# A change to a kernel

A Trainium2 kernel in raw Bass. Each change is traced through the code before it is run; then its result is given, and at the end why.

## The inputs

From the reference program:

~~~python
D_MODEL = 1024
BATCH = 1
SEQ = 1024
DEPTH = 1
DEC_BATCH = 8
DEC_SEQ = 16
PAST_LEN = 256
CHUNK = 64
Q_BLOCK = 128
SB_HEADS = 8
SB_HEAD_DIM = 64
SB_WIDTH = SB_HEADS * SB_HEAD_DIM
HG_HEADS = 4
HG_HEAD_DIM = 128
HG_WIDTH = HG_HEADS * HG_HEAD_DIM
MIX_WIDTH = SB_WIDTH + HG_WIDTH
IN_COLS = 3 * SB_WIDTH + 4 * HG_WIDTH
SPLITS = [SB_WIDTH, 2 * SB_WIDTH, 3 * SB_WIDTH, 3 * SB_WIDTH + HG_WIDTH,
          3 * SB_WIDTH + 2 * HG_WIDTH, 3 * SB_WIDTH + 3 * HG_WIDTH]
N_MEM = 256
MEM_HEADS = 4
MEM_HEAD_DIM = 128
MEM_WIDTH = MEM_HEADS * MEM_HEAD_DIM
D_FF = 4 * D_MODEL
EPS = 1e-6
kernel_name = 'hybrid_sb_hgrn2_stream_encoder'
_drawn_inputs = setup_inputs
def setup_inputs(seed: int = 0) -> dict:
    key = jax.random.key(seed)
    ks = jax.random.split(key, 24)
    def nrm(k, shape, scale):
        return jax.random.normal(k, shape, jnp.float32) * scale
    def gain(k, shape):
        return 1.0 + 0.02 * jax.random.normal(k, shape, jnp.float32)
    return {
        'x_prompt': nrm(ks[0], (BATCH, SEQ, D_MODEL), 1.0),
        'x_sample': nrm(ks[1], (DEC_BATCH, DEC_SEQ, D_MODEL), 1.0),
        'mem_prompt': nrm(ks[2], (BATCH, N_MEM, D_MODEL), 1.0),
        'cache_sb_k': nrm(ks[3], (DEPTH, DEC_BATCH, PAST_LEN, SB_HEADS, SB_HEAD_DIM), 1.0),
        'cache_sb_v': nrm(ks[4], (DEPTH, DEC_BATCH, PAST_LEN, SB_HEADS, SB_HEAD_DIM), 1.0),
        'state_hgrn': nrm(ks[5], (DEPTH, DEC_BATCH, HG_HEADS, HG_HEAD_DIM, HG_HEAD_DIM), 0.3),
        'cache_mem_k': nrm(ks[6], (DEPTH, DEC_BATCH, N_MEM, MEM_HEADS, MEM_HEAD_DIM), 1.0),
        'cache_mem_v': nrm(ks[7], (DEPTH, DEC_BATCH, N_MEM, MEM_HEADS, MEM_HEAD_DIM), 1.0),
        'lb_logits': nrm(ks[8], (DEPTH, HG_WIDTH), 0.5),
        'norm_mix': gain(ks[9], (DEPTH, D_MODEL)),
        'w_in': nrm(ks[10], (DEPTH, D_MODEL, IN_COLS), D_MODEL ** -0.5),
        'sb_gain': gain(ks[11], (DEPTH, SB_WIDTH)),
        'hg_gain': gain(ks[12], (DEPTH, HG_HEADS, HG_HEAD_DIM)),
        'w_out': nrm(ks[13], (DEPTH, MIX_WIDTH, D_MODEL), MIX_WIDTH ** -0.5),
        'norm_mem_q': gain(ks[14], (DEPTH, D_MODEL)),
        'norm_mem_kv': gain(ks[15], (DEPTH, D_MODEL)),
        'w_mq': nrm(ks[16], (DEPTH, D_MODEL, MEM_WIDTH), D_MODEL ** -0.5),
        'w_mk': nrm(ks[17], (DEPTH, D_MODEL, MEM_WIDTH), D_MODEL ** -0.5),
        'w_mv': nrm(ks[18], (DEPTH, D_MODEL, MEM_WIDTH), D_MODEL ** -0.5),
        'w_mo': nrm(ks[19], (DEPTH, MEM_WIDTH, D_MODEL), MEM_WIDTH ** -0.5),
        'norm_ffn': gain(ks[20], (DEPTH, D_MODEL)),
        'w_ffn1': nrm(ks[21], (DEPTH, D_MODEL, D_FF), D_MODEL ** -0.5),
        'w_ffn2': nrm(ks[22], (DEPTH, D_FF, D_MODEL), D_FF ** -0.5),
        'norm_final': gain(ks[23], (D_MODEL,)),
    }
def setup_inputs(seed=0):
    import zlib
    import numpy as np
    out = dict(_drawn_inputs(seed))
    spreads = {}
    factors = {'sb_gain': 4.648,
     'hg_gain': 8.0,
     'norm_mem_q': 8.0,
     'norm_mem_kv': 2.87,
     'norm_ffn': 3.711,
     'norm_final': 2.904}
    for name, (base, spread) in spreads.items():
        noise = np.random.default_rng([zlib.crc32(name.encode()), seed]).standard_normal(out[name].shape)
        drawn = base * np.exp(spread * noise) if base else spread * noise
        out[name] = __import__('jax').numpy.asarray(drawn.astype(out[name].dtype))
    for name, factor in factors.items():
        out[name] = (out[name] * factor).astype(out[name].dtype)
    return out
~~~

## The kernel

This version passes the check below. Parts that the changes do not touch are left out, as marked.

~~~python
from contextlib import ExitStack
import concourse.bass as bass
from concourse import mybir
F32 = mybir.dt.float32
F32R = mybir.dt.float32r
U8 = mybir.dt.uint8
ALU = mybir.AluOpType
ACT = mybir.ActivationFunctionType
AX_X = mybir.AxisListType.X
P = 128
D = 1024
KB = D // P
# ... lines 13 to 20 left out
HD = 64
PAIRS = SBW // P
# ... lines 23 to 29 left out
KH = KB // 2
UNITS = DFF // (2 * P)
# ... lines 32 to 89 left out
def build(nc, a, o, stop=99):
    ctx = ExitStack()
    with ctx:
# ... lines 93 to 96 left out
        PS = ctx.enter_context(nc.psum_tensor("PS", [P, 8, 512], F32))
        cst = sb("cst", [P, C_END], where=ctx)
        ident = cst[:, C_ID:C_ID + P]
# ... lines 100 to 115 left out
        with ExitStack() as heads:
            g_N3 = sb("g_N3", [P, T], where=heads)
            g_N = [sb(f"g_N{i}", [P, T], where=heads) for i in range(3)] + [g_N3]
            with ExitStack() as ph:
# ... lines 120 to 132 left out
                s_tok = sb("s_tok", [P, 2 * P], where=ph)
# ... lines 134 to 194 left out
        ops = layout("ops", F32R,
                     *((row_at(r), f"{x}{i}", (KH, HT)) for x, rows in a_rows.items() for i, r in enumerate(rows)),
# ... lines 197 to 237 left out
        def cut_hi_unit(act, use, s):
            k, n = use
            act.wait_ge(landed[s % 2], n * 16 + 16)
            act.wait_ge(slot_free[s], k + 1)
            act.activation(w_hi[s][:], raw[s % 2][:], ACT.Copy).then_inc(cut_hi[s % 2], 1)
        def cut_lo_unit(dve, use, s):
            k, n = use
# ... lines 245 to 249 left out
        def wait_unit(pe, use, s):
            k, n = use
# ... lines 252 to 318 left out
        def first_act(act, n_mix):
# ... lines 320 to 323 left out
            cut_hi_unit(act, unit_sb(0, 0), 0)
# ... lines 325 to 327 left out
            cut_hi_unit(act, unit_sb(0, 1), 1)
# ... lines 329 to 331 left out
            cut_hi_unit(act, unit_sb(0, 2), 2)
# ... lines 333 to 338 left out
            for n, (s, g) in enumerate(first_q):
# ... lines 340 to 345 left out
                if g == 2 and s < 2:
                    cut_hi_unit(act, unit_sb(1, s), s)
# ... lines 348 to 413 left out
        def norm_act(act, n, between=lambda t: None):
            norm_square(act, n, 0)
            for t in range(n.tiles):
# ... lines 417 to 419 left out
                between(t)
# ... lines 421 to 450 left out
        def norm_dve(dve, n, between=lambda t: None):
            norm_mean(dve, n, 0)
            for t in range(n.tiles + 1):
# ... lines 454 to 459 left out
                between(t)
# ... lines 461 to 465 left out
        def norm_turn(pe, n, t):
            pe.wait_ge(N["xn"], n.base + t + 1)
            for half_ in range(2):
# ... lines 469 to 472 left out
                for k in range(4):
# ... lines 474 to 476 left out
                    last = pe.transpose(PS[:, norm_banks(n, t) + half_, k * P:(k + 1) * P], src, ident)
# ... lines 478 to 481 left out
        def project(pe, s, bank, ntok=T, group=TG):
# ... lines 483 to 493 left out
        def project_group(pe, s, use, g, index, bank, rotate, part=0, parts=1):
            if g == 0 and part == 0:
                wait_unit(pe, use, s)
# ... lines 497 to 509 left out
        def copy_group(act, s, use, g, index, bank, dst, scale, turned=False):
            if g == 2:
                projected(act, use, s)
# ... lines 513 to 515 left out
                out, x = (y.rearrange("p (t c) -> p t c", c=P) for y in (dst[:, g * TG:(g + 1) * TG], PS[:, bank, 0:TG]))
                act.activation(out[:, (g + 1) % 2:3:2, :], x[:, (g + 1) % 2:3:2, ::-1], ACT.Copy, scale=scale)
                act.activation(out[:, g % 2:3:2, :], x[:, g % 2:3:2, :], ACT.Copy, scale=scale).then_inc(gev, 1)
                return
            act.activation(dst[:, g * TG:(g + 1) * TG], PS[:, bank, 0:TG], ACT.Copy, scale=scale).then_inc(gev, 1)
        def projected(eng, use, s):
            eng.wait_ge(slot_free[s], use[0] + 2)
        def bank3(bank):
            return PS[:, bank:bank + 3, 0:TG]
        def as3(x):
            return x.rearrange("p (g c) -> p g c", g=3)
        dv_order, dv_chain = sem("dv_order"), []
        def in_order(dve):
            if not dv_chain:
                dv_chain.append(Order(dve, dv_order))
            return dv_chain[0]
        sb_z = sem("sb_z")
        sb_abs, sb_ex, sb_ln = sem("sb_abs"), sem("sb_ex"), sem("sb_ln")
        sb_arg = sem("sb_arg")
        sb_a = sem("sb_a")
        sb_tc, sb_te = sem("sb_tc"), sem("sb_te")
        sb_av = sem("sb_av")
        sb_o = sem("sb_o")
        sb_tk, sb_tn = sem("sb_tk"), sem("sb_tn")
        sb_prep = sem("sb_prep")
        sb_own = sem("sb_own")
        sb_cK, sb_cV = sem("sb_cK"), sem("sb_cV")
        sb_kst = sem("sb_kst")
        sb_vst = [sem(f"sb_vst{i}") for i in range(2)]
        sb_ost = sem("sb_ost")
        steps = []
        for i in (4, 0, 5, 1, 6, None, 2, 7, 3):
            steps += [(i, first, min(4, i + 1 - first)) for first in reversed(range(0, i + 1, 4))] \
                if i is not None else [None]
        US = steps.index(None)
        UP = len(steps)
        UT = UP * PAIRS
        EVACS = 10
        EXTRA = {1: "E", 2: "K", 3: "c0", 5: "c1"}
        chunk_of = {}
        for u in range(UT):
            p, v = divmod(u, UP)
            for what in (["V"] if v == 0 else []) + ([EXTRA[v]] if v in EXTRA else []) + ["a"]:
                chunk_of[what, u if what == "a" else p] = len(chunk_of)
        def step_of(u):
            return steps[u % UP]
        def keys_of(u):
            return step_of(u)[2] * P if step_of(u) else PAST + NQ
        def diagonal(u):
            return step_of(u) is None or step_of(u)[1] + step_of(u)[2] == step_of(u)[0] + 1
# ... lines 566 to 572 stand in the diff
            return s_E[u % 3][:, 0:2 * keys_of(u)]
        def weights_of(u):
            return flat_of(u).rearrange("p (h n) -> p h n", h=2)
        HALVES = (1, 2, 2, 1, 1, 1, 1, 2, 2, 1, 1, 2, 1)
        def fills(u):
            p, v = divmod(u, UP)
            if p == PAIRS - 1:
                return [(HG_ORDER[n // 6], n // 2 % 3, n % 2, 2) for n in range(max(0, 2 * v - 1), min(24, 2 * v + 1))]
            before = sum(HALVES[:v])
            return [(n // 6, n // 2 % 3, n % 2, 2) for n in range(before, before + HALVES[v])]
        def next_index(p, s):
            return 3 * p + 3 + s if p + 1 < PAIRS else hg_index(0, s)
        def next_use(p, s):
            return unit_sb(p + 1, s) if p + 1 < PAIRS else unit(0, s)
        def cuts(u):
            p, v = divmod(u, UP)
            if p == PAIRS - 1:
                use = {2: (0, 2), 4: (0, 3), 7: (0, 0), 8: (1, 1)}.get(v)
                return [(unit(*use), use[1])] if use else []
            if v == 1:
                return [(unit_sb(p + 1, 2), 2)]
            if v == 2 and p:
                return [(unit_sb(p + 1, 1), 1)]
            if v == 6 and p + 2 < PAIRS:
                return [(unit_sb(p + 2, 0), 0)]
            if p + 2 == PAIRS and v == 8:
                return [(unit(0, 1), 1)]
            return []
        def late_scores(u):
            return u < 2 or step_of(u + 2) is None
        def sb_pe(pe):
            def z(u):
                p, v = divmod(u, UP)
                q, k = s_q[p % 2], s_k[p % 2]
                if u >= 2:
                    pe.wait_ge(sb_arg, u - 1)
                if v == 0:
                    pe.wait_ge(gev, 9 * p + 6)
                if step_of(u):
                    i, first, n = step_of(u)
                    for hh in range(2):
                        rows = slice(HD * hh, HD * hh + HD)
                        last = pe.matmul(z_of(u)[:, hh, :], q[rows, i * P:(i + 1) * P],
                                         k[rows, first * P:(first + n) * P], start=True, stop=True)
                else:
                    pe.wait_ge(sb_prep, p + 1)
                    pe.wait_ge(sb_te, chunk_of["c1", p] + 1)
                    for s in range(NS):
                        j = s % 4
# ... lines 622 to 626 left out
            def transposes(u):
# ... lines 628 to 630 left out
                for hh in range(2):
                    for j in range(step_of(u)[2] if step_of(u) else 2):
                        last = pe.transpose(PS[:, 4 + hh, j * P:(j + 1) * P], e[:, hh, j * P:(j + 1) * P], ident)
                if not step_of(u):
                    pe.wait_ge(sb_own, u // UP + 1)
                    for g in range(2):
                        last = pe.transpose(PS[:, 4 + g, 2 * P:3 * P], s_own[:, g, :], ident)
                last.then_inc(sb_tc, 1)
            def eight(src, what, p):
                turned(what, p)
                for t in range(8):
                    last = pe.transpose(PS[:, 4 + t // 4, (t % 4) * P:(t % 4 + 1) * P], src(t), ident)
                last.then_inc(sb_tc, 1)
            def extra(u):
                p, v = divmod(u, UP)
                if v == 1:
                    turned("E", p)
                    pe.transpose(PS[:, 4, 0:P], s_k[p % 2][:, SEQ:T], ident)
                    pe.transpose(PS[:, 5, 0:P], s_v[:, SEQ:T], ident).then_inc(sb_tc, 1)
                if v == 2:
                    eight(lambda t: s_k[p % 2][:, t * P:(t + 1) * P], "K", p)
                if v in (3, 5):
                    g = (v - 3) // 2
                    pe.wait_ge(sb_cK, 32 * p + 16 * g + 16)
                    eight(lambda t: s_cK[:, t, :], f"c{g}", p)
            def av(u):
                p, v = divmod(u, UP)
                pe.wait_ge(sb_te, chunk_of["a", u] + 1)
                vt = s_vt[p % 2]
                if diagonal(u):
                    pe.wait_ge(sb_o, outs_before(u))
                if step_of(u):
                    i, first, n = step_of(u)
                    for j in range(n):
                        for hh in range(2):
                            last = pe.matmul(PS[HD * hh:HD * hh + HD, 6, 0:P],
                                             vt[:, first + j, HD * hh:HD * hh + HD],
                                             s_aT[:, hh, j * P:(j + 1) * P],
                                             start=diagonal(u) and j == 0, stop=first == 0 and j == n - 1)
                else:
                    pe.wait_ge(sb_cV, 16 * p + 16)
                    for g in range(2):
                        for kt in range(3):
                            for s in range(4):
                                v_ = s_cV[:, 8 * g + 2 * s + kt, :] if kt < 2 else vt[:, SMP, :]
                                last = pe.matmul(PS[32 * s:32 * s + 32, 6, (2 + g) * P:(3 + g) * P],
                                                 s_aT[:, g, kt * P + s * 32:kt * P + (s + 1) * 32], v_,
                                                 start=kt == 0, stop=kt == 2)
                last.then_inc(sb_av, 1)
# ... lines 680 to 686 stand in the diff
            for u in range(UT):
                p, v = divmod(u, UP)
                late = u + 2 < UT and late_scores(u)
                if u + 2 < UT and not late:
                    z(u + 2)
                ahead = late and u > 1
                if ahead:
                    s, g, part, parts = fills(u)[0]
                    project_group(pe, s, next_use(p, s), g, next_index(p, s), 7, 1, part, parts)
                if u:
                    av(u - 1)
                if ahead:
                    z(u + 2)
                if v == 0:
                    pe.wait_ge(gev, 9 * p + 9)
                    eight(lambda t: s_v[:, t * P:(t + 1) * P], "V", p)
                extra(u)
                for n, (s, g, part, parts) in enumerate(fills(u)):
                    if n == 1:
                        transposes(u)
                    if n or not ahead:
                        project_group(pe, s, next_use(p, s), g, next_index(p, s), 7, 1, part, parts)
                    if late and not ahead and n == 0:
                        z(u + 2)
                if len(fills(u)) < 2:
                    transposes(u)
                if v == US + 1:
                    sample_turn(p)
            av(UT - 1)
        def sb_act(act):
            def explog(u, between=None):
                e, f = weights_of(u), flat_of(u)
                act.wait_ge(sb_z, u + 1)
                if u >= 3:
                    act.wait_ge(sb_tc, chunk_of["a", u - 3] + 1)
                act.activation(e, z_of(u), ACT.Abs).then_inc(sb_abs, 1)
                act.wait_ge(sb_abs, u + 1)
                act.activation(f, f, ACT.Exp, scale=-1.0).then_inc(sb_ex, 1)
                if between is not None:
                    copy_next(between)
                act.wait_ge(sb_ex, u + 1)
                act.activation(f, f, ACT.Ln, bias=1.0).then_inc(sb_ln, 1)
            def weights(u):
                f = flat_of(u)
                act.wait_ge(sb_arg, u + 1)
                act.activation(f, f, ACT.Exp).then_inc(sb_a, 1)
            def copy_out(u):
                n = step_of(u)[2] if step_of(u) else 3
                act.wait_ge(sb_tc, chunk_of["a", u] + 1)
                act.wait_ge(sb_av, u)
                act.activation(s_aT[:, :, 0:n * P], PS[:, 4:6, 0:n * P], ACT.Copy).then_inc(sb_te, 1)
            def tokens(u):
                act.wait_ge(sb_av, u + 1)
                if u // UP:
                    act.wait_ge(sb_tn, u // UP)
                act.activation(s_tok[:], PS[:, 6, 2 * P:4 * P], ACT.Copy).then_inc(sb_tk, 1)
            def copy_values(p):
                act.wait_ge(sb_tc, chunk_of["V", p] + 1)
                if p >= 2:
                    act.wait_ge(sb_vst[p % 2], 32 * (p // 2))
                act.activation(s_vt[p % 2][:, 0:SMP, :].rearrange("p (b t) c -> p b (t c)", b=2), PS[:, 4:6, :],
                               ACT.Copy).then_inc(sb_te, 1)
            def copy_extra(u):
                p, v = divmod(u, UP)
                if v not in EXTRA:
                    return
                act.wait_ge(sb_tc, chunk_of[EXTRA[v], p] + 1)
                if v in (1, 2) and p:
                    act.wait_ge(sb_kst, 32 * p)
                if v == 1:
                    act.activation(s_kt[:, SMP, :], PS[:, 4, 0:P], ACT.Copy)
                    act.activation(s_vt[p % 2][:, SMP, :], PS[:, 5, 0:P], ACT.Copy).then_inc(sb_te, 1)
                elif v == 2:
                    act.activation(s_kt[:, 0:SMP, :].rearrange("p (b t) c -> p b (t c)", b=2), PS[:, 4:6, :],
                                   ACT.Copy).then_inc(sb_te, 1)
                else:
                    g = (v - 3) // 2
                    act.activation(s_KT[:, 4 * g:4 * g + 4, 0:PAST],
                                   PS[:, 4:6, :].rearrange("p b c -> p (b c)").rearrange("p (s k) -> p s k", k=PAST),
                                   ACT.Copy).then_inc(sb_te, 1)
            def copy_next(u):
                p = u // UP
                for s, g, part, parts in fills(u):
                    if part == parts - 1:
                        dst = (s_q[(p + 1) % 2], s_k[(p + 1) % 2], s_v)[s] if p + 1 < PAIRS else g_N[s]
                        copy_group(act, s, next_use(p, s), g, next_index(p, s), 7, dst, q_scale(s, p + 1 == PAIRS),
                                   turned=s == 2 and p + 1 == PAIRS)
            explog(0)
# ... lines 775 to 780 stand in the diff
                behind = u > 2 and late_scores(u - 1)
                if behind:
                    copy_next(u)
                inside = not step_of(u) and u // UP < PAIRS - 1
                if u + 2 < UT and not late:
                    explog(u + 2, u if inside else None)
                copy_extra(u)
                if u % UP == US + 1:
                    tokens(u - 1)
                if not behind and not inside:
                    copy_next(u)
# ... lines 792 to 799 stand in the diff
            od = in_order(dve)
            def exponent(u):
                n, e, z = keys_of(u), weights_of(u), z_of(u)
                w = P if step_of(u) else NQ
                tri, neg = (C_TRI, C_NEG) if step_of(u) else (C_TRI16, C_NEG16)
                def mask(c):
                    return cst[:, c:c + w].unsqueeze(1).broadcast_to([P, 2, w])
                dve.wait_ge(sb_ln, u + 1)
                od.then(dve.scalar_tensor_tensor(e, z, 0.0, e, ALU.max, ALU.add))
                if diagonal(u):
                    od.then(dve.tensor_tensor(e[:, :, n - w:n], e[:, :, n - w:n], mask(tri), ALU.mult))
                f = flat_of(u)
                od.then(dve.tensor_tensor_scan(f[:, ::-1], s_rst[:, 512 - n:512 + n], f[:, ::-1], 0.0,
                                               ALU.mult, ALU.add))
                if not diagonal(u):
                    for hh in range(2):
                        ins = dve.scalar_tensor_tensor(e[:, hh, :], z[:, hh, :], s_sum[:, hh:hh + 1], e[:, hh, :],
                                                       ALU.subtract, ALU.subtract)
                    ins.then_inc(sb_arg, 1)
                    return
                if step_of(u) and step_of(u)[1] > 0:
                    od.then(dve.tensor_copy(s_sum[:], e[:, :, 0]))
                od.then(dve.tensor_tensor(e, z, e, ALU.subtract))
                dve.tensor_tensor(e[:, :, n - w:n], e[:, :, n - w:n], mask(neg), ALU.add).then_inc(sb_arg, 1)
            def prepare(p):
                dve.wait_ge(gev, 9 * p + 6)
                if p:
                    dve.wait_ge(sb_z, UP * (p - 1) + US + 1)
                for hh in range(2):
                    rows = slice(hh * HD, (hh + 1) * HD)
                    dve.tensor_copy(s_QB[rows, :, hh * NQ:(hh + 1) * NQ],
                                    s_q[p % 2][rows, SEQ:T].rearrange("p (s c) -> p s c", c=NQ))
                dve.tensor_copy(s_KT[:, :, PAST:PAST + NQ],
                                s_k[p % 2][:, SEQ:T].rearrange("p (s c) -> p s c", c=NQ)).then_inc(sb_prep, 1)
            def own(u):
                p = u // UP
                dve.wait_ge(sb_a, u + 1)
                if p:
                    dve.wait_ge(sb_tc, chunk_of["a", u - UP] + 1)
                for g in range(2):
                    ins = dve.tensor_tensor(s_own[:, g, :].rearrange("p (s c) -> p s c", c=NQ),
                                            weights_of(u)[:, g, PAST:PAST + NQ].unsqueeze(1).broadcast_to([P, NS, NQ]),
                                            cst[:, C_BLK + g * P:C_BLK + (g + 1) * P]
                                            .rearrange("p (s c) -> p s c", c=NQ), ALU.mult)
                ins.then_inc(sb_own, 1)
            def out(u):
                p = u // UP
                dve.wait_ge(sb_av, u + 1)
                if step_of(u):
                    i = step_of(u)[0]
                    if p:
                        dve.wait_ge(sb_ost, 16 * p)
                    dve.tensor_copy(s_o[:, i * P:(i + 1) * P], PS[:, 6, 0:P]).then_inc(sb_o, 1)
                    return
                dve.wait_ge(sb_tn, p + 1)
                if p:
                    dve.wait_ge(sb_ost, 16 * p)
# ... lines 857 to 868 stand in the diff
                    own(u)
                for use, s in cuts(u - 1) if u else ():
                    cut_lo_unit(dve, use, s)
            for u in (UT - 2, UT - 1):
                if last_of_out(u):
                    out(u)
        names = ("tcap tln karg k cum tr i gcap gln gsp gsig gate darg dexp ql lvl pred "
                 "ecum qe kdarg kdexp kd kdt im u s o sout oh sq ms lr rs eg x s0 el st_x st_s st_z").split()
        G = {n: sem("hg_" + n) for n in names}
        NLV = len(LEVELS)
        NL = 3 + NLV
        NPK = 3 + NLV + 1
        LASTH = HG_HEADS - 1
        def lcols(n):
            return T if n == 0 or LEVELS[n - 1] < NQ else SEQ
        def tiles_in(x):
            return x[:].rearrange("p (t c) -> p t c", c=P)
        def slots(n):
            return 5 if LEVELS[n - 1] < NQ else 4
        def level_bank(n):
            return 2 * (n % 2)
        def level_out(n):
            b = level_bank(n)
            return PS[:, b:b + 2, :].rearrange("p a c -> p (a c)")[:, 0:slots(n) * P]\
                .rearrange("p (s c) -> p s c", c=P)
        HG_ORDER = (1, 2, 3, 0)
        def hg_copied(h, s):
            return 9 * PAIRS + 12 * h + 3 * HG_ORDER.index(s) + 3
        def hg_index(h, s):
            return 3 * PAIRS + 4 * h + HG_ORDER.index(s)
        def hg_fill(h):
            units = [(h + 1, 2), (h + 1, 3), (h + 1, 0), (h + 2, 1)]
            return [(c, s, g) for c, s in units if c < HG_HEADS for g in range(3)]
        def fill_bank(s, g):
            return 6 if (s, g) in ((0, 2), (1, 2)) else 7
        def fill_behind(h, s, g):
            if (s, g) == (2, 0):
                return 2 if h else 4
            return {(0, 2): 2, (1, 0): 2, (1, 2): 3}.get((s, g), 1)
        thirds = [(4 * c, min(4 * c + 4, NT)) for c in range(3)]
        def values_bank(h, c):
            return 7 if h == LASTH and c == 2 else c
        def gate_of(h):
            return g_N[3] if h % 2 == 0 else g_G
        def query_of(h):
            return g_N[0] if h % 2 == 0 else g_Q1
        def hg_cuts(h, n):
            c, s = {2: (h + 1, 3), 5: (h + 1, 0), 6: (h + 2, 1), 7: (h + 2, 2)}.get(n, (None, None))
            return [(c, s)] if c is not None and h < LASTH else []
        M = {n: sem("mem_" + n) for n in
             "in gain sq ms rs xn tr hi ev kt kte rows hr lr sq1 sqa ss rows2 st mean pow".split()}
# ... lines 920 to 930 left out
        def hg_pe(pe):
            def values_first(h, cs):
                pe.wait_ge(gev, hg_copied(h, 2))
                for c in cs:
# ... lines 935 to 941 left out
                    for t in range(t0, t1):
                        last = pe.transpose(PS[:, values_bank(h, c), (t - t0) * P:(t - t0 + 1) * P],
                                            g_N[2][:, t * P:(t + 1) * P], ident)
                    last.then_inc(G["tr"], 1)
            def mem_norm():
                pe.wait_ge(G["lr"], LASTH)
                for t in range(2):
                    pe.wait_ge(M["xn"], t + 1)
                    for half_ in range(2):
                        for k in range(4):
                            kb = 4 * half_ + k
                            last = pe.transpose(PS[:, 4 + 2 * t + half_, k * P:(k + 1) * P],
                                                mem_row(t)[:, kb * P:(kb + 1) * P], ident)
# ... lines 955 to 966 left out
            def mem_tokens(i, pair):
# ... lines 968 to 971 left out
                for t in range(2):
                    for s in (2 * pair, 2 * pair + 1):
                        last = pe.transpose(PS[:, 7, (2 * t + s % 2) * P:(2 * t + s % 2 + 1) * P],
                                            mem_T(R_MEM + i, s)[:, t * P:(t + 1) * P], ident)
# ... lines 976 to 999 left out
            for h in range(HG_HEADS):
# ... lines 1001 to 1050 left out
                for c, (t0, t1) in enumerate(thirds):
                    if c == 2:
                        pe.wait_ge(G["kdt"], h * 3 + 1)
                    for t in range(t0, t1):
                        last = pe.transpose(PS[:, 4 + c % 2, (t - t0) * P:(t - t0 + 1) * P],
                                            g_kT[:, t * P:(t + 1) * P], ident)
# ... lines 1057 to 1069 left out
                for b in range(2):
                    rows = slice(64 * b, 64 * b + 64)
                    last = pe.matmul(PS[:, 2 + b, :], g_QL[rows, SEQ:T], g_D[rows, 0:512], start=True, stop=True)
# ... lines 1073 to 1120 left out
        def hg_act(act):
# ... lines 1122 to 1162 left out
            def row_high(k):
                act.wait_ge(M["rows"], 64)
                act.activation(h_hi[:, k, :], flat_row(r_lo, k), ACT.Copy, scale=m_gain[:, k:k + 1]).then_inc(M["hr"], 1)
            def row_square(k):
                act.wait_ge(M["rows"], 64)
# ... lines 1168 to 1219 left out
            cut_hi_unit(act, unit(1, 2), 2)
# ... lines 1221 to 1227 left out
            for h in range(HG_HEADS):
# ... lines 1229 to 1241 left out
                for n in range(1, NLV + 1):
# ... lines 1243 to 1245 left out
                    for c, s in hg_cuts(h, n):
                        if c < R_MEM:
                            cut_hi_unit(act, unit(c, s), s)
# ... lines 1249 to 1263 left out
                else:
                    cut_hi_unit(act, unit(R_OUT, 0), 0)
# ... lines 1266 to 1279 left out
                else:
                    mem_tokens(0, 1)
                    cut_hi_unit(act, unit(R_OUT, 1), 1)
                    mem_tokens(1, 0)
                    cut_hi_unit(act, unit(R_OUT, 2), 2)
# ... lines 1285 to 1300 left out
                if h == LASTH:
                    mem_tokens(1, 1)
                    cut_hi_unit(act, unit(R_OUT, 3), 3)
# ... lines 1304 to 1552 left out
        def out_act(act, round0, nkb, norm, first=lambda act, p: None, between=lambda t: None):
            passes = nkb // 2
            for p in range(passes):
                first(act, p)
                if p == passes - 1:
                    norm_act(act, norm, between)
                for s in pass_slots(p):
                    cut_hi_unit(act, unit(round0 + p // 2 + 1, s), s)
        def out_dve(dve, sems, round0, nkb, norm, banks=(4, 5, 6, 7), scaled=lambda dve, p, t: None,
# ... lines 1562 to 1565 left out
            for p in range(passes):
                half_ = p % 2
                for t in range(NT):
# ... lines 1569 to 1577 left out
                    if scale is None:
# ... lines 1579 to 1592 left out
        def mo_ready(pe, p, t):
            if (p, t) == (1, 0):
                sample_turn(pe, NU - 1)
# ... lines 1596 to 1637 left out
        tiles_of = lambda rows: rows.rearrange("p a b -> p (a b)")[:, 0:2 * NS * P].rearrange("p (b c) -> p b c", c=P)
# ... lines 1639 to 1707 left out
        def sample_turn(pe, n):
            pe.wait_ge(CN["tk"], units_c[n][0] + 1)
            for g in range(2):
                last = pe.transpose(PS[:, 2 + n % 2, g * P:(g + 1) * P], c_tok[:, g * P:(g + 1) * P], ident)
            last.then_inc(CN["tn"], 1)
        def cross_pe(pe):
# ... lines 1714 to 1734 left out
            def keys(k):
# ... lines 1736 to 1739 left out
                for j in range(4):
                    last = pe.transpose(PS[:, 7, j * P:(j + 1) * P], c_K[hd % 2][:, 4 * (k % 4) + j, :], ident)
                last.then_inc(CN["kt"], 1)
            def transposes(n):
# ... lines 1744 to 1748 left out
                for j in range(2 * units_c[n][2]):
                    last = pe.transpose(PS[:, 2 + n % 2, j * P:(j + 1) * P], c_P(n)[:, j * P:(j + 1) * P], ident)
# ... lines 1751 to 1780 left out
            for n in range(NU):
                if n + 2 < NU:
                    z(n + 2)
                if is_sample(n - 2):
                    sample_turn(pe, n - 2)
                if key_chunk(n) is not None:
# ... lines 1787 to 1798 left out
        def cross_act(act):
# ... lines 1800 to 1816 left out
            def high(n):
                grp = ogroup(n)
                if grp is not None:
# ... lines 1820 to 1824 left out
            def tokens(n):
                act.wait_ge(CN["av"], n + 1)
                act.activation(c_tok[:], PS[:, 2 + n % 2, 2 * P:4 * P], ACT.Copy).then_inc(CN["tk"], 1)
# ... lines 1828 to 1831 left out
            for n in range(NU):
                if is_sample(n - 2):
                    high(n - 2)
                if key_chunk(n) is not None:
# ... lines 1836 to 1838 left out
                if is_sample(n - 1):
                    tokens(n - 1)
# ... lines 1841 to 1847 left out
                if n in (2, 4, 6, 8):
                    cut_hi_unit(act, unit(R_MO, n // 2 - 1), n // 2 - 1)
            tokens(NU - 1)
            high(NU - 1)
        def cross_dve(dve):
# ... lines 1853 to 1869 left out
            def low(n):
                grp = ogroup(n)
                if grp is not None:
# ... lines 1873 to 1910 left out
        LASTU = UNITS - 1
# ... lines 1912 to 1917 left out
        a_sum, a_cut, a_low = Since(sb_z, UT), Since(sb_abs, UT), Since(sb_ex, UT)
        x_sq = Since(sb_prep, PAIRS)
        g_s_in, g_s_hi, g_s_lo = Since(sb_ln, UT), Since(sb_arg, UT), Since(sb_a, UT)
# ... lines 1921 to 1947 left out
        def w_block(x, n):
            if x in f_T:
                return f_T[x]
            rows = slice(0, KH) if x in ("B11", "T1") else slice(KH, KB)
            cols = slice(0, P) if x in ("B11", "B21") else slice(P, 2 * P)
            return f_raw[n % 2][:, rows, cols]
# ... lines 1954 to 2024 left out
        def u_wait(eng, q):
            k = q // GU
            eng.wait_ge(f_in[k % 2].sem, f_in[k % 2].n(16 * (UNITS // 2 + k // 2 + 1)))
            if q < 2:
                eng.wait_ge(f_p, FF_AT["P7", LASTU] + 1)
            elif q < 4:
                eng.wait_ge(f_p, FF_AT["P5", LASTU] + 1)
# ... lines 2032 to 2054 left out
        def s_wait(eng, g, x):
            eng.wait_ge(g_s_in.sem, g_s_in.n(32 * (g + 1)))
            if g == 0:
                eng.wait_ge(f_p, FF_AT["P4", LASTU] + 1)
# ... lines 2059 to 2113 left out
        def sum_high(act, x, i=None):
            hi, raw_ = (a_hi[x], a_raw[x]) if i is None else (part(a_hi[x], i), part(a_raw[x], i))
            act.activation(hi, raw_, ACT.Copy).then_inc(a_cut.sem, 1)
        def sum_low(dve, x, i=None):
            dve.wait_ge(a_cut.sem, a_cut.n(SUM_CUT[x, i]))
            lo, raw_, hi = (y if i is None else part(y, i) for y in (a_lo[x], a_raw[x], a_hi[x].bitcast(F32)))
            dve.tensor_tensor(lo, raw_, hi, ALU.subtract).then_inc(a_low.sem, 1)
        def sum_raw(dve, x, y, z, i=None):
            out, p, m = (a_raw[w] if i is None else part(a_raw[w], i) for w in (x, y, z))
# ... lines 2123 to 2263 left out
        def ff1_act(act):
# ... lines 2265 to 2298 left out
            for s, (what, n) in enumerate(FF):
# ... lines 2300 to 2302 left out
                if (what, n) == ("P4", LASTU):
# ... lines 2304 to 2319 left out
        def ff1_dve(dve):
# ... lines 2321 to 2323 left out
            def out_of(what, n):
# ... lines 2325 to 2334 left out
                if n < LASTU:
# ... lines 2336 to 2359 left out
            for s, (what, n) in enumerate(FF):
# ... lines 2361 to 2370 left out
                if (what, n) == ("P4", LASTU):
                    s_low(dve, 0, 0)
                    s_low(dve, 0, 1)
        def ff2_pe(pe):
# ... lines 2375 to 2381 left out
            def wait_bank(k, t):
                g, i = divmod(k, 7)
                if t == "S":
                    pe.wait_ge(g_s_lo.sem, g_s_lo.n(2 * g + (1, 2, 0, 0, 0, 1, 2)[i]))
                    if i == 0:
                        pe.wait_ge(f_ev, ADD[k - 1, 2] if g else EV["X12", LASTU])
# ... lines 2388 to 2391 left out
                elif i == 0 and g == 0:
                    if t < 2:
                        pe.wait_ge(f_cp, CP["P4", LASTU - 1])
                    else:
                        pe.wait_ge(f_ev, EV["X11", LASTU])
# ... lines 2397 to 2400 left out
                elif i == 1 and g == 0:
                    pe.wait_ge(f_cp, CP["P4", LASTU])
                elif i in (1, 2):
                    pe.wait_ge(f_ev, ADD[k - 2, t])
                elif i == 5 and t == 3:
                    pe.wait_ge(f_ev, ADD[k - 6, 3] if g else EV["X12", LASTU])
# ... lines 2407 to 2484 left out
        def ff2_dve(dve):
# ... lines 2486 to 2542 left out
            for q in range(NPC - GU):
                k, kb = divmod(q, GU)
                g, i = divmod(k, 7)
                if by_tile(k) and kb == 0:
                    for t in tiles_of_product(k):
                        if (k, t) == (1, "S"):
                            token_sums(dve, LASTU)
# ... lines 2550 to 2618 left out
        def _(sp):
# ... lines 2620 to 2638 left out
            for t in range(NT):
                src = a["x_prompt"][t * P:(t + 1) * P, :] if t < SMP else a["x_sample"]
                sp.dma_start(X[:, t, :], src).then_inc(xl[t], 16)
                if t == 0:
                    sp.dma_start(ident, a["cst"][:, C_ID:C_ID + P]).then_inc(ld("id"), 16)
# ... lines 2644 to 2659 left out
            for p in range(PAIRS):
# ... lines 2661 to 2664 left out
                if p:
                    sp.wait_ge(sb_av, UP * (p - 1) + US + 1)
                sp.dma_start(s_cV[:], cache_tiles(a["cache_sb_v"], col)).then_inc(sb_cV, 16)
                if p:
                    sp.wait_ge(sb_o, EVACS * p)
# ... lines 2670 to 2694 left out
            sp.wait_ge(sb_o, EVACS * PAIRS)
# ... lines 2696 to 2704 left out
            for h in range(HG_HEADS):
# ... lines 2706 to 2724 left out
                if h == LASTH - 1:
# ... lines 2726 to 2730 left out
                    for k in range(4):
                        sp.dma_start(flat_row(r_lo, k), mixT[k * P:(k + 1) * P, :]).then_inc(M["rows"], 16)
# ... lines 2733 to 2795 left out
            def store_u(n):
                sp.wait_ge(f_u, n + 1)
                sp.dma_start(uD[:, n, 0:2 * T], f_ub[n % 2]).then_inc(f_st[n % 2], 16)
                sp.dma_start(uD[:, n, 2 * T:UW].rearrange("p (a b) -> p a b", a=3), f_S).then_inc(f_st[n % 2], 16)
            def block_unit(x, g):
                half_f, half_d = int(x[1]) - 1, int(x[2]) - 1
                sp.dma_start(g_raw[x], w2[:, g * GU:(g + 1) * GU, half_f, half_d * HS:(half_d + 1) * HS])\
                  .then_inc(g_in[x].sem, 16)
            U_COL = {"A11": 0, "S3": HS, "A12": T, "A22": T + HS, "S1": 2 * T, "S2": 2 * T + HS, "S4": 2 * T + 2 * HS}
            def stored(g):
                for i in range(2):
                    sp.wait_ge(f_st[i], 32 * (g + 1) * GU // 2)
            def u_unit(k):
                g, i = divmod(k, 7)
                stored(g)
                if k >= 2:
                    sp.wait_ge(u_cut_lo.sem, u_cut_lo.n(GU * (k - 1)))
                col = U_COL[A_OF[PRD[i]]]
                sp.dma_start(g_ur[k % 2], uD[:, g * GU:(g + 1) * GU, col:col + HS]).then_inc(f_in[k % 2].sem, 16)
            def sample_unit(g):
                stored(g)
                if g:
                    sp.wait_ge(g_s_lo.sem, g_s_lo.n(2 * g))
                for x in range(2):
                    sp.dma_start(g_sr[:, :, x, :], uD[:, g * GU:(g + 1) * GU, x * T + SEQ:x * T + T])\
                      .then_inc(g_s_in.sem, 16)
            def cut_of(k):
                sp.wait_ge(w_cut_lo.sem, w_cut_lo.n(NFF + GU * (k + 1)))
            sp.wait_ge(w_cut_lo.sem, w_cut_lo.n(0))
            sp.wait_ge(u_cut_lo.sem, u_cut_lo.n(0))
            pair_unit(0)
            sp.wait_ge(CN["av"], NU)
            load_gain(a["norm_ffn"], D)
            for t in range(NT):
                if t == SMP - 1:
                    for s in range(2):
                        sp.wait_ge(slot_free[s], unit(R_MO, s)[0] + 2)
                    pair_unit(1)
                sp.wait_ge(mo_s[1], MO_AT[1, t] + 1)
                sp.dma_start(xD[t], X[:, t, :]).then_inc(xl[t], 16)
            for n in range(UNITS - 2):
                sp.wait_ge(w_cut_lo.sem, w_cut_lo.n(FF_AT["P3", n] + 1))
                pair_unit(n + 2)
                store_u(n)
            def stream_back(t):
                sp.dma_start(X2[:, t, :], xD[t]).then_inc(xl[t], 16)
            sp.wait_ge(w_cut_lo.sem, w_cut_lo.n(FF_AT["P3", LASTU - 1] + 1))
            block_unit("B11", 0)
            sp.wait_ge(f_p, FF_AT["P2", LASTU] + 1)
            for t in (SMP, 0, 1, 2, 3):
                stream_back(t)
            sp.wait_ge(w_cut_lo.sem, w_cut_lo.n(FF_AT["P3", LASTU] + 1))
            u_unit(0)
            sample_unit(0)
            sp.wait_ge(f_p, FF_AT["P6", LASTU] + 1)
# ... lines 2851 to 2860 stand in the diff
            for k in range(3, NPR):
                u_unit(k)
                if k == 4:
                    store_u(LASTU)
                g, i = divmod(k - 2, 7)
                if i == 3 and g + 1 < TURNS:
                    sp.wait_ge(f_t, 4 * UNITS + 8 * (g + 1))
                    cut_of(7 * g + 1)
                    block_unit("B11", g + 1)
                    block_unit("B21", g + 1)
                    sample_unit(g + 1)
                if i == 5 and g + 1 < TURNS:
                    cut_of(7 * g + 5)
                    block_unit("B12", g + 1)
                if i == 6 and g + 1 < TURNS:
                    cut_of(7 * g + 6)
                    block_unit("B22", g + 1)
                if k == 16:
                    sp.wait_ge(f_st[1], 32 * (UNITS // 2))
                    sp.dma_start(g_gain, a["norm_final"].rearrange("(a n) -> a n", a=1).broadcast_to([P, D]))\
                      .then_inc(ld("gain"), 16)
            for n, t in enumerate(FIN):
                rows = o["yp"][t * P:(t + 1) * P, :] if t < SMP else o["ys"]
                if n < 5:
                    sp.wait_ge(N["xn"], n_fin.base + n + 1)
                    sp.dma_start(rows, X2[:, t, :]).then_inc(N["out"], 16)
                else:
                    sp.wait_ge(N["xn"], n_fin.base + n + 1)
                    sp.dma_start(rows[:, HS:D], X2[:, t, HS:D]).then_inc(N["out"], 16)
                    sp.wait_ge(fin_out, n - 4)
                    sp.dma_start(rows[:, 0:HS], X2[:, t, 0:HS]).then_inc(N["out"], 16)
            sp.wait_ge(N["out"], 16 * (NT + 4))
        @block.gpsimd
        def _(pool):
            pool.memset(half[:], -0.5).then_inc(ld("half"), 1)
            pool.wait_ge(ld("half"), 1)
            norm_pool(pool, n_mix)
            barrier(pool, B_MIX)
            barrier(pool, B_SB)
            pool.memset(g_keep[:], 1.0).then_inc(keep_made, 1)
            pool.wait_ge(keep_made, 1)
            pool.memset(g_keep[:, 0:SEQ:P], 0.0)
            pool.memset(g_keep[:, SEQ:T:NQ], 0.0).then_inc(keep_made, 1)
            hg_pool(pool)
            norm_pool(pool, n_mq)
            norm_pool(pool, n_ff)
            norm_pool(pool, n_fin)
        @block.tensor
        def _(pe):
            for s in range(SLOTS):
# ... lines 2911 to 2923 left out
        def _(act):
# ... lines 2925 to 2930 left out
            out_act(act, R_OUT, KB, n_mq, first=wo_first, between=lambda t: mq_between(act, t))
# ... lines 2932 to 2982 left out
~~~

## The check

Each version is built for the chip and then run in the instruction-level simulator with its race detector on. The run must end, and the outputs must be finite and agree with the reference within bounds. A version can fail by a data race, a semaphore race, a deadlock, NaN or inf, wrong values, a read of memory that it has not written, or a refusal by the build. The simulator fills memory that was never written with NaN and refuses most reads of bytes that still belong to an earlier tile. The race detector takes semaphore waits and drains, with what follows from them, as order. Queue order serves between TensorE's matmuls and transposes, except in the row-tile case below; on another engine it does not order a compute instruction's write after an earlier compute instruction's read, whatever the distance. It also counts as data races, when nothing orders them, two engines on one PSUM bank and 32-partition quadrant, reads included; two matmuls from different row tiles of one tiling mode into one bank and quadrant; and two Pool instructions in which different Q7 cores both read or both write the same 16 partitions, the cores being counted from each operand's start partition. A wait on an engine's compute instruction covers its earlier compute instructions. Most reads of SBUF or PSUM bytes last written under another tensor's name are refused, padding included.

## Change 1, to the kernel above

~~~diff
--- before.py
+++ after.py
@@ -566,7 +566,8 @@
         def last_of_out(u):
             return step_of(u) is None or step_of(u)[1] == 0
         def outs_before(u):
-            return EVACS * (u // UP) + sum(1 if steps[v] else 2 for v in range(u % UP) if last_of_out(v))
+            n = sum(1 if steps[v] else 2 for v in range(u % UP) if last_of_out(v))
+            return EVACS * (u // UP) + (n - 2 if u % UP in (US + 1, US + 2) else n)
         def z_of(u):
             return PS[:, 2 * (u % 2):2 * (u % 2) + 2, 0:keys_of(u)]
         def flat_of(u):
@@ -680,7 +681,7 @@
             def sample_turn(p):
                 pe.wait_ge(sb_tk, p + 1)
                 for g in range(2):
-                    last = pe.transpose(PS[:, 6, g * P:(g + 1) * P], s_tok[:, g * P:(g + 1) * P], ident)
+                    last = pe.transpose(PS[:, 6, (2 + g) * P:(3 + g) * P], s_tok[:, g * P:(g + 1) * P], ident)
                 last.then_inc(sb_tn, 1)
             z(0)
             z(1)
@@ -775,6 +776,8 @@
             explog(1)
             for u in range(UT):
                 weights(u)
+                for use, s in cuts(u):
+                    cut_hi_unit(act, use, s)
                 if u % UP == 0:
                     copy_values(u // UP)
                 late = u + 2 < UT and late_scores(u)
@@ -792,8 +795,6 @@
                 copy_out(u)
                 if late:
                     explog(u + 2)
-                for use, s in cuts(u):
-                    cut_hi_unit(act, use, s)
         def q_scale(s, hgrn):
             return (P if hgrn else HD) ** -0.5 if s == 0 else 1.0
         def sb_dve(dve):
@@ -857,12 +858,14 @@
                 for hh in range(2):
                     rows = slice(hh * HD, (hh + 1) * HD)
                     dve.tensor_copy(s_o[rows, SEQ:T].rearrange("p (s c) -> p s c", c=NQ),
-                                    PS[rows, 6, 0:2 * P].rearrange("p (s c) -> p s c", c=32)
+                                    PS[rows, 6, 2 * P:4 * P].rearrange("p (s c) -> p s c", c=32)
                                     [:, :, hh * NQ:(hh + 1) * NQ]).then_inc(sb_o, 1)
             for u in range(UT):
                 exponent(u)
-                if u >= 2 and last_of_out(u - 2):
+                if u >= 2 and last_of_out(u - 2) and step_of(u - 2):
                     out(u - 2)
+                if u >= 3 and not step_of(u - 3):
+                    out(u - 3)
                 if u % UP == 2:
                     prepare(u // UP)
                 if not step_of(u):
@@ -2851,10 +2854,10 @@
             block_unit("B21", 0)
             sp.wait_ge(f_p, FF_AT["P7", LASTU] + 1)
             u_unit(1)
-            store_u(LASTU - 1)
             block_unit("B12", 0)
             sp.wait_ge(f_p, FF_AT["P5", LASTU] + 1)
             block_unit("B22", 0)
+            store_u(LASTU - 1)
             u_unit(2)
             for t in (4, 5, 6, 7):
                 stream_back(t)
~~~

### Trace

1. Hunks in order.
- a) `outs_before` subtracts 2 for `u % UP in (US + 1, US + 2)`; it sets the `sb_o` wait in `av`.
- b) `sample_turn` transposes into bank 6 columns 2P:4P instead of 0:2P.
- c) The `cut_hi_unit` loop moves from the end of the ACT step to just after `weights(u)`; semaphores `landed`, `slot_free`, `cut_hi`.
- d) The sample `out` reads bank 6 columns 2P:4P.
- e) The sample `out` runs at DVE step u+3 instead of u+2.
- f) `store_u(LASTU - 1)` moves behind two `block_unit` calls on SP.

2. The step list, by v as (i, first, n): 0 (4,4,1), 1 (4,0,4), 2 (0,0,1), 3 (5,4,2), 4 (5,0,4), 5 (1,0,2), 6 (6,4,3), 7 (6,0,4), 8 None, 9 (2,0,3), 10 (7,4,4), 11 (7,0,4), 12 (3,0,4). So US=8 and UP=13. `last_of_out` holds at v = 1, 2, 4, 5, 7, 8 (two increments), 9, 11, 12, which sums to 10 = `EVACS`. Diagonal steps: 0, 2, 3, 5, 6, 8, 9, 10, 12.

3. `sb_o` counts for p=0 in the new DVE order. `out(1)`, `out(2)`, `out(4)`, `out(5)`, `out(7)` give 1 to 5, the last at step 9. Step 10 has no `out`, since `step_of(8)` is None. Step 11 runs `out(9)` (6), then `out(8)` (7, 8). Step 13 runs `out(11)` (9), step 14 `out(12)` (10). Each pair still ends on 10p+10, so `sp.wait_ge(sb_o, EVACS * p)` keeps its meaning. For the last pair, u=47 is read at step 50, inside UT=52.

4. New waits in `av`: v=9 has n=7, waits 5; v=10 has n=8, waits 6; v=11 is not diagonal and has no `sb_o` wait; v=12 has n=9, waits 9, which is `out(11)`. Formerly `av(9)` waited 7 and `av(10)` waited 8, both covering the two sample copies.

5. Is bank 6 kept apart around `av(9)` and `sample_turn`? PE step 9 runs `av(8)`, ..., `transposes(9)`, `sample_turn(0)`. `sample_turn` waits `sb_tk` ≥ 1, so the ACT read in `tokens(8)` of columns 2P:4P is complete before the overwrite. `av(9)` follows in PE step 10 by queue order, and `out(7)` is behind its wait of 5. `out(9)` waits `sb_av` ≥ 10, which covers `sample_turn` too. The first_mm of `av(9)` clears bits, not data, so the transposed tokens survive. These accesses are ordered.

6. Is the sample read ordered against `av(10)`? `av(10)` runs in PE step 11 with `pe.wait_ge(sb_te, chunk_of["a", u] + 1)` and `pe.wait_ge(sb_o, outs_before(u))` = 6. It writes `PS[HD * hh:HD * hh + HD, 6, 0:P]`, all four quadrants across both hh. `sb_o` reaches 6 when `out(9)` completes. The next DVE instructions are the two copies of `out(8)`, reading `PS[rows, 6, 2 * P:4 * P]`. Their waits are `sb_av` ≥ 9 and `sb_tn` ≥ 1, both met long before, so they do not wait for `av(10)`.

7. Does another chain put `out(8)` before `av(10)`? The PE waits ahead of it are as follows. `z(13)` in step 11 waits `sb_arg` ≥ 12, that is `exponent(11)`, which precedes both `out(9)` and `out(8)` on DVE. `sb_te` for chunk 10 comes from `copy_out(10)`, behind `weights(10)`, which needs only `exponent(10)`. The cuts at v=8 and below chain to `cut_lo_unit` at DVE step 9 or earlier, and `z(13)`'s `gev` wait comes from ACT copies that cannot lie past step 11's head. The first DVE instruction after `out(8)` that a PE wait names is `exponent(12)`, through `z(14)` in PE step 12, after `av(10)`. So a PE write and a DVE read meet in bank 6, same quadrants, different columns. The Trainium skill, "PSUM — Partial Sum Buffer", states that two engines on one bank and quadrant collide even at disjoint columns, and the check counts this as a data race. It first arises at p=0 and repeats in every pair.

8. Hunk c, at p=0: the v=1 cut of slot 2 waits `slot_free[2]` for the earlier projection, which `explog(0)`-time code or `first_act` has already consumed; v=6 cuts slot 0, whose fills n=0 to 5 end at v=3 (halves 1, 2, 2, 1). At p=3, v=2 cuts slot 2 and v=4 slot 3, first used at n=6 (v=3) and n=12 (v=6). The v=7 cut of slot 0 serves n=18 (v=9), and the v=8 cut of slot 1 follows its last fill at v=3. No cycle shows in the printed lines; `wait_unit` and the loads are left out.

9. Hunk f: `store_u(LASTU - 1)` keeps its own `sp.wait_ge(f_u, n + 1)` and now sits behind more waits. `block_unit("B12", 0)` loses that wait but keeps `f_p` ≥ P7. The layouts of `g_raw` and `f_ub` are left out. This stage runs far later than the attention phase.

10. Weighing: the counts of steps 3 to 5 hold, but the wait of 6 in `av(10)` leaves both sample copies unordered against matmuls into bank 6. No wait links them on any schedule, and it comes in the first pair, ahead of anything hunk f could cause. The forecast is a PSUM bank conflict reported as a data race between `av(10)` and `out(8)`.

Verdict before the run: it fails with a data race (chance of passing: 5 in 100).

### Result

The version failed with a data race.

~~~text
PsumBankConflict: PSUM bank conflict (core 0): PE WRITE(PS) and the earlier DVE READ(PS) both use PSUM bank 6, partitions 0-31, and nothing orders them: the earlier instruction is DVE instruction #123 and engine PE is only synchronized with DVE instructions through #122.
Prior Instruction I-15082 : DVE TensorCopy wait:S[sb_tn]>=1 out=[dt.float32@sbuf_s_o_set+1024:[[1152, 64], [1, 128]]] in=[dt.float32@PS_set+3328:[[4096, 64], [32, 8], [1, 16]]]  update:S[sb_o]++1
Current Instruction I-1586 :  PE Matmult wait:S[sb_o]>=6 out=[dt.float32@PS_set+3072:[[4096, 64], [1, 128]]] in=[dt.float32@sbuf_s_aT_set:[[1024, 128], [1, 128]], dt.float32@sbuf_s_vt0_set+512:[[1152, 128], [1, 64]]] start_tensor_calc=True stop_tensor_calc=False tile_size=(128, 64) tile_position=(0, 0) 
~~~

## Trying a fix

Steps 6 and 7 found this: PE's matmul waiting `sb_o` ≥ 6 is `av(10)`, and DVE #123 is the first sample copy of `out(8)`, one past #122, `out(9)`. The repair makes `av(10)` wait for 8, keeping the subtraction for `US + 1` alone.

~~~diff
--- before.py
+++ after.py
@@ -568,5 +568,5 @@
         def outs_before(u):
             n = sum(1 if steps[v] else 2 for v in range(u % UP) if last_of_out(v))
-            return EVACS * (u // UP) + (n - 2 if u % UP in (US + 1, US + 2) else n)
+            return EVACS * (u // UP) + (n - 2 if u % UP == US + 1 else n)
         def z_of(u):
             return PS[:, 2 * (u % 2):2 * (u % 2) + 2, 0:keys_of(u)]
~~~

With 8, `av(10)` follows both sample copies, which need only `sb_tn` and earlier `av` results, so no cycle arises. `av(9)` keeps 5. The moved cut at p=2, v=8 now waits for fill n=11 of that same step, which PE reaches without a later ACT result. The left-out loads and the buffers around the delayed `store_u` remain the main risk. Chance of passing: 83 in 100.

The patched version passed the check.

The pass confirms that a wait of 8 in `av(10)` orders both sample copies before its matmuls: a cure. It gives up the overlap of `av(10)` with that read; `av(9)` keeps 5. One slip: "need only `sb_tn` and earlier `av` results" omits `dve.wait_ge(sb_ost, 16 * p)` for later pairs, already met by the pair's `out(1)`. That PE reaches fill n=11 without a later ACT result rested on left-out lines of `project_group`; the run ended without a deadlock. The moved cuts and store were not tested alone, and the patched version was not run on a chip.

## Why change 1 failed

The deciding rule is in the Trainium skill, "PSUM — Partial Sum Buffer": accesses by two engines to one bank and 32-partition quadrant must be ordered, even at different addresses. Before the change the sample copies ran at DVE step 10, ahead of `out(9)`, and the unsubtracted `outs_before` made `av(9)` and `av(10)` wait behind them. A chip is exposed too: by that page, overlapping accesses raise `PSUM_COLLISION` and readers mostly get wrong data.

The trace in hindsight. The forecast was right, and step 6 decided it. Step 7 holds too, though its clause on `z(13)`'s `gev` wait gave no count: at p=1, v=0 the wait is `gev` ≥ 15, the sixth copy for pair 1, which is n=11 in `fills(8)` and is made by `copy_next(8)` inside `explog(10, 8)` in ACT step 8. Step 8 left out the tightest moved cut: at p=2, v=8 slot 1 is cut for `unit(0, 1)` while its last fill, n=11, belongs to the same step. It also rested on left-out lines for `slot_free[2]`, as step 9 did on left-out layouts. The patched version keeps the moved cuts and the moved `store_u(LASTU - 1)`, and it passed, so neither fails the check there.

To carry over. When a PSUM evacuation is deferred and a wait count is lowered to match, recount which increments each later matmul's wait covers. Moving the data to other columns of the same bank and quadrant does not remove the need to order the two engines.
